# A change to a kernel

A Trainium2 kernel in raw Bass. Each change is traced through the code before it is run; then its result is given, and at the end why.

## The inputs

From the reference program:

~~~python
D_MODEL = 1024
BATCH = 1
SEQ = 1024
DEPTH = 1
N_MIXERS = 4
GROUP_W = D_MODEL // N_MIXERS
D_MIX = N_MIXERS * GROUP_W
NORM_EPS = 1e-6
POOL_WINDOWS = (2, 4, 8, 16)
POOL_CG = GROUP_W // 4
HEAD_DIM = 64
ATT_HEADS = GROUP_W // HEAD_DIM
ATT_KV_HEADS = 2
ATT_WINDOW = 128
ATT_BLOCK = 128
CONV_W = 3
RWKV_HEAD = 64
RWKV_HEADS = GROUP_W // RWKV_HEAD
LORA_W = 32
LORA_A = 32
LORA_V = 32
LORA_G = 64
RWKV_GN_EPS = 64e-5
N_A = GROUP_W
N_B = (ATT_HEADS + 2 * ATT_KV_HEADS) * HEAD_DIM
N_C = 3 * GROUP_W
N_D = 3 * GROUP_W + LORA_W + LORA_A + LORA_G
N_IN = N_A + N_B + N_C + N_D
N_GROUPS = 4
EXP_PER_GROUP = 8
N_EXPERTS = N_GROUPS * EXP_PER_GROUP
TOP_K_IN_GROUP = 2
D_EXPERT = 128
kernel_name = 'hybrid_parallel_heads_hmoe'
~~~

The reference program's inputs, by name, type and shape:

~~~text
x: float32 [1, 1024, 1024]
c: float32 [1, 1024]
w_ada: float32 [1, 1024, 6144]
b_ada: float32 [1, 6144]
norm1_g: float32 [1, 1024]
norm2_g: float32 [1, 1024]
w_in: float32 [1, 1024, 2432]
w_out: float32 [1, 1024, 1024]
pool_w: float32 [1, 4, 64, 64]
pool_scale: float32 [1, 256]
attn_sinks: float32 [1, 4]
conv_w: float32 [1, 3, 256]
rwkv_mu: float32 [1, 896]
rwkv_w0: float32 [1, 256]
rwkv_w2: float32 [1, 32, 256]
rwkv_a0: float32 [1, 256]
rwkv_a2: float32 [1, 32, 256]
rwkv_g2: float32 [1, 64, 256]
rwkv_k_k: float32 [1, 256]
rwkv_k_a: float32 [1, 256]
rwkv_r_k: float32 [1, 256]
rwkv_ln_g: float32 [1, 256]
rwkv_ln_b: float32 [1, 256]
rwkv_v0: float32 [0, 256]
rwkv_v1: float32 [0, 256, 32]
rwkv_v2: float32 [0, 32, 256]
moe_w_grp: float32 [1, 1024, 4]
moe_b_grp: float32 [1, 4]
moe_w_exp: float32 [1, 1024, 32]
moe_b_exp: float32 [1, 32]
moe_w_gate: float32 [1, 32, 1024, 128]
moe_w_up: float32 [1, 32, 1024, 128]
moe_w_down: float32 [1, 32, 128, 1024]
final_g: float32 [1024]
~~~

## The kernel

This version passes the check below. Parts that the changes do not touch are left out, as marked.

~~~python
from contextlib import ExitStack
import numpy as np
import concourse.bass as bass
from concourse import mybir
F32 = mybir.dt.float32
I32 = mybir.dt.int32
U32 = mybir.dt.uint32
ALU = mybir.AluOpType
ACT = mybir.ActivationFunctionType
AX = mybir.AxisListType
ds = bass.ds
P = 128
D = 1024
T = 1024
KD = D // P
NT = T // P
HD = 64
CH = 64
PAD = 16
TW = T + PAD
EPS = 1e-6
GN_EPS = 64e-5
E = 32
# ... lines 24 to 32 left out
B_R, B_K, B_V, B_LORA, B_POOL, B_Q, B_KEY, B_VAL, B_BG, B_CG, B_XI = 0, 2, 4, 6, 7, 9, 11, 12, 13, 15, 17
NB = 19
ORDER = [B_Q, B_Q + 1, B_KEY, B_VAL, B_POOL, B_POOL + 1, *range(B_BG, NB), *range(B_R, B_POOL)]
N_ATT, N_POOL, N_CONV = 4, 6, 12
MIXED = range(N_CONV, NB)
SLOT0 = 5
COL_POOL, COL_ATT, COL_CONV, COL_RWKV = 0, 256, 768, 1536
ZB = 7
R_ADA, R_G1, R_G2, R_MU, R_W0, R_A0, R_KK, R_KA, R_RK, R_LNG, R_LNB, R_PS, R_CW, NR = \
    0, 48, 56, 64, 71, 73, 75, 77, 79, 81, 83, 85, 87, 93
M_SH1, M_SC1, M_GT1, M_SH2, M_SC2, M_GT2 = 0, 8, 16, 24, 32, 40
# ... lines 44 to 48 left out
class Chain:
    def __init__(self, eng, sem):
        self.eng, self.sem, self.base, self.n, self.loop = eng, sem, 0, 0, None
    def at(self):
        return self.base + self.n if self.loop is None else self.loop[0] * self.loop[1] + (self.base + self.n)
    def note(self, ins):
        ins.then_inc(self.sem, 1)
        self.n += 1
    def wait(self):
        self.eng.wait_ge(self.sem, self.at())
    def step(self, ins):
        self.note(ins)
        self.wait()
# ... lines 62 to 67 left out
def build(nc, w, out):
    ctx = ExitStack()
    with ctx:
        def sb(name, shape, dt=F32):
            return ctx.enter_context(nc.sbuf_tensor(name, shape, dt))
        def sem(name):
            return ctx.enter_context(nc.semaphore(name))
        PS = [ctx.enter_context(nc.psum_tensor(f"bank{i}", [P, 512], F32)) for i in range(8)]
        xn2_d = nc.dram_tensor("xn2_d", [T, D], F32, kind="Internal")
        y_d = nc.dram_tensor("y_d", [2 * T, D], F32, kind="Internal")
        REG_P = sb("REG_P", [P, NB * TW])
        REG_W = sb("REG_W", [P, 15360])
        REG_Y = sb("REG_Y", [P, 8192])
        def area(reg, at, *shape):
            n = int(np.prod(shape))
            v = reg[:, at:at + n]
            names = "abcd"[:len(shape)]
            if len(shape) > 1:
                v = v.rearrange(f"p ({' '.join(names)}) -> p {' '.join(names)}", **dict(zip(names, shape)))
            return v, at + n
# ... lines 88 to 95 stand in the diff
        yT = REG_Y[:, :].rearrange("p (k t) -> p k t", k=KD)
        qz, o = area(REG_W, A_ATT, 4, P)
        vs, o = area(REG_W, o, 2 * P)
# ... lines 99 to 101 left out
        ptT, _ = area(REG_Y, 7 * T, 4, 2, P)
        pm1, o = area(REG_Y, 4 * T, TW)
        pm2, o = area(REG_Y, o, TW)
# ... lines 105 to 111 stand in the diff
        Lc, o = area(REG_W, o, 2, W2)
        Lm, o = area(REG_W, o, 2, W2)
# ... lines 114 to 119 left out
        KR, o = area(REG_W, o, 2, 2, W2)
# ... lines 121 to 132 left out
        vt_, o = area(REG_P, o, 2, 4 * HD)
        wk, o = area(REG_P, o, 8, 2, HD)
        uz, o = area(REG_P, o, 8, 2, HD)
        ab, o = area(REG_P, o, 8, 2, HD)
        ak, o = area(REG_P, o, 8, 2, HD)
# ... lines 138 to 144 left out
        wo_b, _ = area(REG_P, NB * TW - 2 * D, 2, D)
# ... lines 146 to 149 left out
        x1, o = area(REG_P, 0, NT, D)
# ... lines 151 to 158 left out
        for reg, at in places:
# ... lines 160 to 169 left out
        fg, o = area(REG_Y, o, D)
# ... lines 171 to 175 left out
        tii, o = area(REG_Y, o, 2, 2 * NT)
        tii = tii.bitcast(I32)
# ... lines 178 to 185 stand in the diff
        for name, shape in (("ga", (NT, GROUPS)), ("gb", (NT, GROUPS)), ("goh", (NT, GROUPS)), ("xm", (NT, E)), ("ky", (NT, E)),
# ... lines 187 to 192 left out
        for name in ("gm", "gi", "gp", "m1", "i1", "m2", "i2", "e2", "q1", "q2", "b1", "b2", "c1", "c2", "g1", "g2"):
# ... lines 194 to 200 stand in the diff
        ones = sb("ones", [P, P])
        msk = sb("msk", [P, 2, CH])
# ... lines 203 to 209 left out
        rc16 = sb("rc16", [P, 2, PAD])
        cnti = sb("cnti", [P, PAD], I32)
        mhalf = sb("mhalf", [P, 8])
        prow = sb("prow", [NR, P])
        pc = sb("pc", [P, NR])
# ... lines 215 to 221 left out
        mod = sb("mod", [P, 48])
        s1 = sb("s1", [P, KD])
        s2 = sb("s2", [P, KD])
# ... lines 225 to 230 stand in the diff
        nm = sb("nm", [P, 4])
# ... lines 232 to 237 left out
        S = sb("S", [P, 5, 2, HD])
# ... lines 239 to 249 left out
        def mskb():
# ... lines 251 to 265 stand in the diff
                 "w_ops w_tok w_tka w_abp w_ab w_akp w_ak w_bl w_x1 w_xp w_xa w_xta w_t1p w_t1 w_x2p w_x2t w_w1p w_w1 w_uzp w_uz "
                 "w_rgp w_G w_re w_pre w_hp w_S w_yp w_y w_mean w_yc w_bonp w_bon w_yT "
                 "wo_ld xr_ld op_ps op_x1 op_xn op_tp op_ta op_td op_lg op_lgd "
# ... lines 269 to 284 stand in the diff
        wo_v = v["w_out"].rearrange("l (k p) n -> (l p) k n", p=P)
# ... lines 286 to 289 left out
        def _(sp):
            def row(n, r, k):
                return sp.dma_start(prow[r:r + k, :], v[n])
            sp.dma_start(cc[:, :], v["c"].rearrange("b (p k) -> (b p) k", k=KD)).then_inc(s["ld_c"], 16)
# ... lines 294 to 312 stand in the diff
                    for n in range(2):
                        c0 = COL_ATT + (b - B_Q + 2 * n) * HD
                        sp.dma_start(win[:, u, :, n * HD:(n + 1) * HD], win_v[:, :, c0:c0 + HD]).then_inc(s_win[u], 16)
# ... lines 316 to 322 left out
                else:
# ... lines 324 to 329 stand in the diff
                h = 64 * (g % 2)
                sp.dma_start(pw[h:h + 64, g // 2, h:h + 64], v["pool_w"][0, g]).then_inc(s["ld_misc"], 16)
            sp.dma_start(lor[0:32, :], v["rwkv_w2"][0]).then_inc(s["ld_misc"], 16)
# ... lines 333 to 341 stand in the diff
            sp.dma_start(wr[:, :, GROUPS:], v["moe_w_exp"].rearrange("l (k p) n -> (l p) k n", p=P)).then_inc(s["ld_misc"], 16)
            for i in range(2):
                sp.dma_start(gtb[:, i], v["b_ada"][:, (2 + 3 * i) * D:(3 + 3 * i) * D].to_broadcast([P, D])).then_inc(s["ld_misc"], 16)
            sp.wait_ge(s["acc_ready"], 4)
            for i in range(2, NB):
                sp.wait_ge(s["proj_ps"], i - 1)
                load_win(i)
                for h in range(2 * (i - 4), 2 * (i - 4) + 2) if 4 <= i < 12 else ():
                    if h >= 2:
                        sp.wait_ge(s["acb_ready"], h - 1)
                    sp.dma_start(adb[:, h % 2], ada_v[:, :, 2048 + h * 256:2304 + h * 256]).then_inc(s_ada[h % 2], 16)
            sp.wait_ge(s["w_go"], 1)
            sp.dma_start(wo_a, wo_v[:, 0:KD - 2]).then_inc(s["wo_ld"], 16)
            sp.dma_start(wo_b, wo_v[:, KD - 2:]).then_inc(s["wo_ld"], 16)
            sp.wait_ge(s["w_yT"], TURNS)
            for j in range(NT):
                sp.dma_start(x1[:, j], xd[j * P:(j + 1) * P, :]).then_inc(s["xr_ld"], 16)
# ... lines 359 to 372 left out
            sp.dma_start(fg, v["final_g"].rearrange("(o n) -> o n", o=1).to_broadcast([P, D])).then_inc(s["xr_ld"], 16)
# ... lines 374 to 382 left out
            with sp.Fori(0, n_ov) as i:
                sp.wait_ge(s["ov_go"], i + 1)
                e = sp.value_load(eid_view(i), min_val=0, max_val=E - 1)
                load_expert(0, e, s["ov_w"])
            sp.wait_ge(s["f_go"], 1)
            for j in range(NT):
                for n in range(2):
# ... lines 390 to 398 stand in the diff
            def keep(o_, in_, pattern, base, cm, op=ALU.is_ge, fill=0.0):
                ch.step(gp.affine_select(out=o_, in_=in_, compare_op=op, fill=fill, base=base, pattern=pattern,
                                         channel_multiplier=cm))
            ch.note(gp.memset(ident[:, :], 0.0))
            ch.note(gp.memset(pw[:, :, :], 0.0))
# ... lines 404 to 414 stand in the diff
                b = 1 << l
                half = lmf[:, l, :].rearrange("p (n h b) -> p n h b", h=2, b=b)[:, :, 1, :]
# ... lines 417 to 434 left out
            for c in range(2):
                ch.step(gp.tensor_copy(rc16[:, c, :], cnti[:, :]))
                for h in range(2):
                    rows = rc16[64 * h:64 * h + 64, c, :]
                    ch.step(gp.tensor_scalar(rows, rows, float(2 << (2 * c + h)), None, ALU.min))
# ... lines 440 to 451 stand in the diff
            gp.wait_ge(s["pad_ready"], 1)
            gp.wait_ge(s["rt_c"], 1)
            ch.step(gp.memset(pm1[:, 0:PAD], 0.0))
            ch.step(gp.memset(pm2[:, 0:PAD], 0.0))
            for c in range(2):
                u = pT[:, B_POOL + c]
                src, dst, steps = u, pm1, 2 + 2 * c
                for n in range(steps):
# ... lines 460 to 467 left out
                    src, dst = dst, (pm2 if dst is pm1 else pm1)
                gp.tensor_tensor(pmd[:, c, :], pmd[:, c, :], u[:, PAD:], ALU.subtract).then_inc(s["pool_d"], 1)
            gp.wait_ge(s["prm_ready"], 1)
            gp.wait_ge(s["proj_act"], N_CONV)
# ... lines 472 to 548 left out
                    gp.sem_inc(s["ov_go"], 1)
            gp.wait_ge(s_sc[0], 16 * E // 2)
            n_ov = gp.value_load(idy[0:1, 0:1], min_val=1, max_val=OVT)
            with gp.Fori(0, n_ov) as i:
# ... lines 553 to 562 left out
                gp.sem_inc(s["ov_go"], 1)
            gp.wait_ge(s_sc[1], 16 * E // 2)
            gp.sem_inc(s["f_go"], 1)
# ... lines 566 to 568 left out
        def _(pe):
            def mm(o_, l, r, start=True, stop=True):
                return pe.matmul(o_, l, r, start=start, stop=stop, skip_group_check=True)
            def columns(out_, sums, n):
# ... lines 573 to 598 stand in the diff
                    pe.wait_ge(s["proj_dve"], done)
# ... lines 600 to 605 stand in the diff
            def scores(nb):
# ... lines 607 to 645 left out
            def sums(nb, gates):
                pe.wait_ge(s["acb_ready"], nb * 2 + 2)
                pe.wait_ge(s["att_v"], nb + 1)
                if gates:
                    last = mm(PS[6][:, :], ones[:, :], acb.rearrange("p a b -> p (a b)"))
# ... lines 651 to 658 stand in the diff
            project(0, 32 * 4, 5, lambda: (flip_probs(0, 0), sums(1, True)))
            def beside(g, u, gates):
# ... lines 661 to 688 left out
            def hb(h):
                return slice(64 * (h % 2), 64 * (h % 2) + 64)
            def cr(c):
                return slice(64 * c, 64 * c + 64)
# ... lines 693 to 721 left out
            def norm_flip(k):
                pe.wait_ge(s["w_nrp"], k)
                pe.transpose(PS[4][0:8, P:2 * P], nrp[:, :], ident[:, :]).then_inc(s["w_nrt"], 1)
# ... lines 725 to 734 left out
            def mean_sums(m):
# ... lines 736 to 738 left out
                mm(PS[5][:, :], bones[:, :], yb.rearrange("p a t -> p (a t)")).then_inc(s["w_mean"], 1)
            def flip_in(bank, src, count):
                for n in range(2):
                    for p in range(2):
                        last = pe.transpose(PS[bank][:, (2 * n + p) * P:(2 * n + p + 1) * P], src(p, slice(n * P, (n + 1) * P)),
# ... lines 744 to 758 stand in the diff
                        last = mm(PS[bank][cr(c), h * wide:(h + 1) * wide], left[cr(c), n * 4 + h, :], right(n * 4 + h, cr(c)))
                last.then_inc(s[done], 1)
            def turn(m):
# ... lines 762 to 821 left out
                for n in range(2):
# ... lines 823 to 844 stand in the diff
                    wait("w_G", 2, c + 1)
                    wait("w_re", 2, c + 1)
                    for n in range(2):
                        for h in range(4):
                            i, at = n * 4 + h, (n * 2 + h // 2) * HD
                            o_ = PS[2 + c][hb(h), at:at + HD]
                            mm(o_, bt[cr(c), n, h * HD:(h + 1) * HD], uz[cr(c), i, 0, :], n == 0 and h < 2, False)
                            last = mm(o_, kt[cr(c), n, h * HD:(h + 1) * HD], vt_[cr(c), n, h * HD:(h + 1) * HD], False, False)
                    last.then_inc(s["w_pre"], 1)
                if more:
                    norm_back(front_norm(m + 1))
                wait("w_pre", 4, 4)
                for n in range(2):
                    for c in range(2):
# ... lines 859 to 861 left out
                        for h in range(4):
                            at = (n * 2 + h // 2) * HD
                            last = mm(PS[2 + c][hb(h), at:at + HD], G[hb(h), n, c, h // 2, :], S[hb(h), i % 5, h // 2, :], False, True)
                        last.then_inc(s["w_hp"], 1)
                        for h in range(4):
                            at = (n * 2 + h // 2) * HD
# ... lines 868 to 962 left out
        def _(act):
            def fn(o_, i_, f=ACT.Copy, **kw):
                return act.activation(o_, i_, f, **kw)
# ... lines 966 to 984 stand in the diff
                    pT[:, ds(blk, 1), PAD:PAD + 512].rearrange("p o t -> p (o t)")
                if blk is None and i in MIXED:
                    b = ORDER[i]
                    fn(dst, PS[2 * par][:, :], scale=om[:, b:b + 1]).then_inc(s["proj_act"], 1)
                else:
                    fn(dst, PS[2 * par][:, :]).then_inc(s["proj_act"], 1)
            def queries(nb):
# ... lines 992 to 994 left out
                at = slice(nb * P + PAD - P * (1 - k0), nb * P + PAD + P) if isinstance(nb, int) else ds(nb * P + (PAD - P), 2 * P)
# ... lines 996 to 1001 left out
                fn(vs[:, k0 * P:], pT[:, B_VAL, at]).then_inc(s["att_q"], 1)
            def values(nb, par):
                k0 = 1 if isinstance(nb, int) and nb == 0 else 0
                act.wait_ge(s["att_vps"], nb + 1)
                fn(vt[:, par, k0:, :], PS[6][:, k0 * P:256].rearrange("p (a b) -> p a b", b=P)).then_inc(s["att_v"], 1)
            def exps(nb, par):
# ... lines 1008 to 1011 left out
                fn(es[:, :], es[:, :], ACT.Exp).then_inc(s["att_p"], 1)
            def flipped(nb):
                k0 = 1 if isinstance(nb, int) and nb == 0 else 0
                act.wait_ge(s["att_tp"], nb + 1)
# ... lines 1016 to 1024 stand in the diff
                queries(n)
                projected(SLOT0 - 1 + n, n)
# ... lines 1027 to 1049 left out
            def squash(m):
# ... lines 1051 to 1058 left out
                for p in range(2):
                    last = fn(sq[:, p], pT[:, B_K + p, PAD + m * W2:PAD + (m + 1) * W2], ACT.Square,
                              scale=pc[:, R_KK + p:R_KK + p + 1])
                last.then_inc(s["w_sq"], 1)
            def rates(m):
                for i, (dst, done) in enumerate(((lw, "w_th"), (aa, "w_tha"))):
                    act.wait_ge(s["w_lora"], 3 * m + i + 1)
                    for p in range(2):
                        last = fn(dst[:, p], PS[6 + i][:, p * W2:(p + 1) * W2], ACT.Tanh, scale=0.5,
                                  bias=hp[:, 2 * i + p:2 * i + p + 1])
# ... lines 1069 to 1080 left out
            def turn(m):
# ... lines 1082 to 1116 left out
                for i in range(4):
                    n, c = i // 2, i % 2
                    wait("w_hp", 4, i + 1)
                    for p in range(2):
                        at = (n * 2 + p) * HD
# ... lines 1122 to 1134 left out
            def modulated(dst, j, count, tr, done, bank=4):
                act.wait_ge(s[tr], count)
                for k in range(4):
                    last = fn(dst[:, k, :], PS[bank][:, k * P:(k + 1) * P], ACT.Identity, scale=s2[:, k:k + 1],
                              bias=mod[:, M_SH2 + k:M_SH2 + k + 1])
# ... lines 1140 to 1154 left out
            def hidden(e, par, pre="m_", free=True):
# ... lines 1156 to 1158 left out
                fn(th[:, par, :], PS[2 + par][:, 0:P], ACT.Tanh, scale=0.5).then_inc(s[pre + "th"], 1)
# ... lines 1160 to 1168 left out
                hidden(i + E, 0, free=False)
# ... lines 1170 to 1177 stand in the diff
            tt, ts, stt = dve.tensor_tensor, dve.tensor_scalar, dve.scalar_tensor_tensor
# ... lines 1179 to 1182 left out
            ch.step(ts(ct[:, :], ct[:, :], 0.5, 0.5, ALU.mult, ALU.add))
            ch.step(tt(cc[:, :], cc[:, :], ct[:, :], ALU.mult))
# ... lines 1185 to 1209 stand in the diff
            ch.note(ts(hp[:, 0:4], pc[:, R_W0:R_W0 + 4], 0.5, None, ALU.mult))
            ch.note(ts(hp[:, 4:6], pc[:, R_KA:R_KA + 2], 0.5, None, ALU.mult))
            ch.note(ts(hp[:, 6:8], pc[:, R_KA:R_KA + 2], -0.5, 1.0, ALU.mult, ALU.add))
# ... lines 1213 to 1230 stand in the diff
                    pT[:, ds(blk, 1), PAD + 512:PAD + 1024].rearrange("p o t -> p (o t)")
                if blk is not None or i not in MIXED:
                    dve.tensor_copy(dst, PS[2 * par + 1][:, :]).then_inc(s["proj_dve"], 1)
# ... lines 1234 to 1237 left out
                dve.wait_ge(s["proj_act"], i + 1)
                lo, hi = pT[:, b, PAD + 1:PAD + 513], pT[:, b, PAD + 513:PAD + T]
                stt(lo, PS[2 * par][:, :], mu, lo, ALU.mult, ALU.add)
                stt(hi, PS[2 * par + 1][:, 0:511], mu, hi, ALU.mult, ALU.add).then_inc(s["proj_dve"], 1)
# ... lines 1242 to 1245 left out
            def softmax(nb, par):
# ... lines 1247 to 1256 left out
                ts(nm[:, :], mx[:, :], -1.0, None, ALU.mult).then_inc(s["att_nm"], 1)
# ... lines 1258 to 1263 left out
            def flipped(nb):
                k0 = 1 if isinstance(nb, int) and nb == 0 else 0
# ... lines 1266 to 1278 stand in the diff
                if not isinstance(n, int) or n >= 1:
                    dve.wait_ge(s["mod2_ps"], n)
                for par in range(2):
                    dve.wait_ge(s_ada[par], loads)
                    summed(acb[:, par], adb[:, par], "acb_ready")
            def gate_columns(n):
                dve.wait_ge(s["mod2_ps"], n + 1)
                dst = gtb[:, n // 6, (n % 2) * 512:(n % 2 + 1) * 512]
                tt(dst, dst, PS[6][:, :], ALU.add).then_inc(s["mod2_ready"], 1)
            def mod_columns(n):
                dve.wait_ge(s["mod2_ps"], n + 1)
                tt(mod[:, ds(n * 4 + 16, 4)], PS[6][:, 0:4], pc[:, ds(n * 4 + 16, 4)], ALU.add).then_inc(s["mod2_ready"], 1)
# ... lines 1291 to 1509 left out
            ch.step(dve.tensor_reduce(q["gp"], rt["gb"], AX.X, ALU.add))
# ... lines 1511 to 1534 left out
            def step(f):
                for n, side in enumerate(sides):
                    ch.note(f(n, *side))
                ch.wait()
# ... lines 1539 to 1577 left out
            def hidden(e, par, pre="m_", free=True):
# ... lines 1579 to 1582 left out
                stt(ac[:, par, :], a1[:, par, :], 0.5, PS[2 + par][:, P:2 * P], ALU.mult, ALU.mult).then_inc(s[pre + "act"], 1)
            def result(e, par, pre="m_", free=None):
                dve.wait_ge(s[pre + "dn"], e + 1)
                if free is not None:
                    dve.wait_ge(s_sc[par], free)
# ... lines 1588 to 1592 left out
            for e in range(E):
                if e + 1 < E:
                    modulated(xt[:, (e + 1) % 2], e + 2, "m_tx", "m_xd", 1)
                hidden(e, e % 2, free=e >= 2)
# ... lines 1597 to 1608 stand in the diff
                dve.wait_ge(s_w[j], 48 * (E // RING) + 32)
# ... lines 1610 to 1622 stand in the diff
def kernel(**inputs):
# ... lines 1624 to 1637 left out
~~~

## The check

Each version is built for the chip and then run in the instruction-level simulator with its race detector on. The run must end, and the outputs must be finite and agree with the reference within bounds. A version can fail by a data race, a semaphore race, a deadlock, NaN or inf, wrong values, a read of memory that it has not written, or a refusal by the build. The simulator fills memory that was never written with NaN and refuses most reads of bytes that still belong to an earlier tile. The race detector takes semaphore waits and drains, with what follows from them, as order. Queue order serves between TensorE's matmuls and transposes, except in the row-tile case below; on another engine it does not order a compute instruction's write after an earlier compute instruction's read, whatever the distance. It also counts as data races, when nothing orders them, two engines on one PSUM bank and 32-partition quadrant, reads included; two matmuls from different row tiles of one tiling mode into one bank and quadrant; and two Pool instructions in which different Q7 cores both read or both write the same 16 partitions, the cores being counted from each operand's start partition. A wait on an engine's compute instruction covers its earlier compute instructions. Most reads of SBUF or PSUM bytes last written under another tensor's name are refused, padding included.

## Change 1, to the kernel above

~~~diff
--- before.py
+++ after.py
@@ -88,8 +88,8 @@
         pT = REG_P[:, :].rearrange("p (b t) -> p b t", b=NB)
         hT, o = area(REG_W, 0, KD, T)
         A_ATT = o
-        xin, o = area(REG_W, o, 2, D)
-        xn, o = area(REG_W, o, 2, D)
+        xsq, o = area(REG_W, o, 2, D)
+        xin, _ = area(REG_Y, 0, NT, D)
         A_WIN = 15360 - 2 * KD * P
         win, _ = area(REG_W, A_WIN, 2, KD, P)
         ada, _ = area(REG_P, 0, 4, KD, 512)
@@ -105,7 +105,12 @@
         acb, o = area(REG_Y, o, 2, 256)
         assert o <= 7 * T
         adb, _ = area(REG_P, 0, 2, KD, 256)
-        acc, _ = area(REG_Y, 0, 4, 512)
+        acc, o = area(REG_P, 4 * KD * 512, 4, 512)
+        mskf, o = area(REG_P, o, 2, P)
+        lmf, o = area(REG_P, o, 6, P)
+        disti, o = area(REG_P, o, 2 * P)
+        disti = disti.bitcast(I32)
+        assert o <= NB * TW
         pmd = yT[:, 0:2, :]
         W2 = 2 * P
         lw, o = area(REG_W, 0, 2, W2)
@@ -178,8 +183,6 @@
         rowf, o = area(REG_Y, o, 2 * NT)
         gatef, o = area(REG_Y, o, 2 * NT)
         assert o <= 8192 - D
-        disti, _ = area(REG_W, 0, 2 * P)
-        disti = disti.bitcast(I32)
         cmp_, _ = area(REG_Y, 2 * D + 2 * NT * CAP, E * OVT)
         o = NT * D + 3 * SLOT
         rt = {"cmp": cmp_}
@@ -194,7 +197,6 @@
             small[name], o = area(REG_P, o, NT)
         assert o <= NB * TW
         yab = [area(REG_W, j * 2 * D, 2, D)[0] for j in range(NT - 1)] + [area(REG_P, NT * D, 2, D)[0]]
-        fo, _ = area(REG_P, NT * D + 2 * D, 2, D)
         ident = sb("ident", [P, P])
         bones = sb("bones", [P, P])
         tri = sb("tri", [P, P])
@@ -225,6 +227,8 @@
         hp = sb("hp", [P, 8])
         brk = sb("brk", [P, 2, P])
         gtb = sb("gtb", [P, 2, D])
+        diag = sb("diag", [P, 2, P])
+        b0 = sb("b0", [P, 2])
         ss = sb("ss", [P, 2])
         rs = sb("rs", [P, 2])
         mx = sb("mx", [P, 4])
@@ -251,15 +255,13 @@
             return msk[:, :, :].rearrange("p a t -> p (a t)").unsqueeze(1).to_broadcast([P, 4, 2 * CH])
         def identb(n):
             return identq[:, :].unsqueeze(1).to_broadcast([P, n, CH])
-        mskf, o = area(REG_Y, 2 * T, 2, P)
-        lmf, _ = area(REG_Y, o, 6, P)
         v = {n: w[n] for n in w}
         xd = v["x"].rearrange("b t d -> (b t) d")
         outd = out.rearrange("b t d -> (b t) d")
         names = ("ld_c ld_prm ld_misc const_ready sel_ready chain_pool chain_dve  "
                  "prm_t prm_ready silu_t mod1_ps mod1_ready mod2_ps mod2_ready "
-                 "ss_ready ms_ready rstd_ready xn_ready hT_tr hT_act hT_dve "
-                 "proj_ps proj_act proj_dve pad_ready acc_ready acb_ready "
+                 "ss_ready ms_ready rstd_ready xn_ready hT_tr hT_act hT_dve sh_ps sh_ready b0_ready "
+                 "proj_k proj_ps proj_act proj_dve pad_ready acc_ready acb_ready "
                  "att_q att_qk att_vps att_v  att_nm att_p att_pn att_tp att_tpa att_tpd att_o att_y "
                  "pool_d pool_ps pool_y conv_y  "
                  "w_go w_tanh w_lora w_th w_tha w_sg w_gg w_L w_exp w_sq w_ss w_nrm w_nrp w_nrt w_nrT w_nrb w_nbu "
@@ -269,16 +271,16 @@
                  "rt_pos  rt_hot rt_tab rt_ld rt_n "
                  " m_tx m_xa m_xd m_gu m_th m_act m_dn m_yd "
                  "ov_w ov_g ov_sc "
-                 "rt_c rt_e1 rt_e2 rt_oh f_go ov_go att_zero f_x2 f_o").split()
+                 "rt_c rt_e1 rt_e2 rt_oh f_go ov_go f_x2 f_o").split()
         s = {n: sem(n) for n in names}
         s_ada = [sem(f"ld_ada{i}") for i in range(4)]
-        s_x = [sem(f"ld_x{i}") for i in range(2)]
+        s_x = [sem(f"ld_x{i}") for i in range(NT // 2)]
         s_win = [sem(f"ld_win{i}") for i in range(2)]
         s_w = [sem(f"ld_expert{i}") for i in range(RING)]
         s_gx = [sem(f"gathered{i}") for i in range(2)]
         s_sc = [sem(f"scattered{i}") for i in range(2)]
         s_st = [sem(f"st_xn2_{i}") for i in range(2)]
-        s_fo = [sem(f"st_out{i}") for i in range(2)]
+        s_fo = sem("st_out")
         block = ctx.enter_context(nc.Block())
         ada_v = v["w_ada"].rearrange("l (p k) n -> (l p) k n", k=KD)
         win_v = v["w_in"].rearrange("l (k p) n -> (l p) k n", p=P)
@@ -294,19 +296,19 @@
             def load_ada(b):
                 sp.dma_start(ada[:, b], ada_v[:, :, b * 512:(b + 1) * 512]).then_inc(s_ada[b], 16)
             def load_x(j):
-                sp.dma_start(xin[:, j % 2], xd[j * P:(j + 1) * P, :]).then_inc(s_x[j % 2], 16)
+                sp.dma_start(xin[:, 2 * j:2 * j + 2], xd[2 * j * P:2 * (j + 1) * P, :].rearrange("(n p) d -> p n d", p=P))                    .then_inc(s_x[j], 16)
             load_x(0)
-            load_ada(0)
+            load_ada(2)
             load_x(1)
-            load_ada(1)
             rows = [("b_ada", R_ADA, 48), ("norm1_g", R_G1, 8), ("norm2_g", R_G2, 8), ("rwkv_mu", R_MU, 7),
                     ("rwkv_w0", R_W0, 2), ("rwkv_a0", R_A0, 2), ("rwkv_k_k", R_KK, 2), ("rwkv_k_a", R_KA, 2),
                     ("rwkv_r_k", R_RK, 2), ("rwkv_ln_g", R_LNG, 2), ("rwkv_ln_b", R_LNB, 2), ("pool_scale", R_PS, 2)]
             for name, r, k in rows:
                 sp.dma_start(prow[r:r + k, :], v[name].rearrange("l (r n) -> (l r) n", n=P)).then_inc(s["ld_prm"], 16)
             sp.dma_start(prow[R_CW:R_CW + 6, :], v["conv_w"].rearrange("l c (r n) -> (l c r) n", n=P)).then_inc(s["ld_prm"], 16)
-            load_ada(2)
             load_ada(3)
+            load_x(2)
+            load_x(3)
             def load_win(i):
                 b, u = ORDER[i], i % 2
                 if B_Q <= b < B_KEY:
@@ -324,6 +326,8 @@
                     c0 = COL_CONV + (b - B_BG) * P
                 sp.dma_start(win[:, u], win_v[:, :, c0:c0 + P]).then_inc(s_win[u], 32)
             load_win(0)
+            load_ada(0)
+            load_ada(1)
             load_win(1)
             sp.wait_ge(s["const_ready"], 1)
             for g in range(4):
@@ -333,9 +337,6 @@
             sp.dma_start(lor[32:64, :], v["rwkv_a2"][0]).then_inc(s["ld_misc"], 16)
             sp.dma_start(lor[64:128, :], v["rwkv_g2"][0]).then_inc(s["ld_misc"], 16)
             sp.dma_start(sink[:, :], v["attn_sinks"].to_broadcast([P, 4])).then_inc(s["ld_misc"], 16)
-            for j in range(2, NT):
-                sp.wait_ge(s["xn_ready"], j - 1)
-                load_x(j)
             sp.dma_start(rbias[:, 0:GROUPS], v["moe_b_grp"].to_broadcast([P, GROUPS])).then_inc(s["ld_misc"], 16)
             sp.dma_start(rbias[:, GROUPS:], v["moe_b_exp"].to_broadcast([P, E])).then_inc(s["ld_misc"], 16)
             sp.dma_start(wr[:, :, 0:GROUPS], v["moe_w_grp"].rearrange("l (k p) n -> (l p) k n", p=P)).then_inc(s["ld_misc"], 16)
@@ -390,9 +391,8 @@
                     sp.dma_start(yab[j][:, n], y_d[n * T + j * P:n * T + (j + 1) * P, :]).then_inc(s_w[j], 16)
             for j in range(NT):
                 sp.wait_ge(s["f_o"], j + 1)
-                sp.dma_start(outd[j * P:(j + 1) * P, :], fo[:, j % 2]).then_inc(s_fo[j % 2], 16)
-            for n in range(2):
-                sp.wait_ge(s_fo[n], 16 * NT // 2)
+                sp.dma_start(outd[j * P:(j + 1) * P, :], yab[j][:, 0]).then_inc(s_fo, 16)
+            sp.wait_ge(s_fo, 16 * NT)
         @block.gpsimd
         def _(gp):
             ch = Chain(gp, s["chain_pool"])
@@ -404,11 +404,19 @@
             ch.note(gp.memset(bones[:, :], 0.0))
             ch.step(gp.memset(ones[:, :], 1.0))
             keep(ident[:, :], ident[:, :], [[-1, P]], 0, 1, ALU.not_equal, 1.0)
+            ch.note(gp.memset(bones[0:64, 0:64], 1.0))
+            ch.step(gp.memset(bones[64:P, 64:P], 1.0))
             gp.memset(mhalf[:, :], -0.5).then_inc(s["const_ready"], 1)
+            gp.wait_ge(s["const_ready"], 1)
+            def power(out_, in_, n, ready, done, count):
+                gp.wait_ge(s[ready], count)
+                gp.tensor_tensor(out_, in_, mhalf[:, 0:n], ALU.pow).then_inc(s[done], 1)
+            def rstd(j):
+                power(rs[:, j % 2:j % 2 + 1], ss[:, j % 2:j % 2 + 1], 1, "ms_ready", "rstd_ready", j + 1)
+            for j in range(NT):
+                rstd(j)
             keep(tri[:, :], ones[:, :], [[1, P]], -1, -1)
             keep(mskf[:, 1, :], ones[:, :], [[1, P]], 0, -1)
-            ch.note(gp.memset(bones[0:64, 0:64], 1.0))
-            ch.step(gp.memset(bones[64:P, 64:P], 1.0))
             ch.step(gp.tensor_copy(mskf[:, 0, :], tri[:, :]))
             ch.step(gp.memset(lmf, 0.0))
             for l in range(6):
@@ -440,12 +448,7 @@
             gp.memset(S[:, 0], 0.0)
             ch.note(gp.iota(out_row[:, :], pattern=[[P, 2 * NT]], base=0, channel_multiplier=1))
             gp.memset(tbl[:, :, :], OOB).then_inc(s["sel_ready"], 1)
-            def power(out_, in_, n, ready, done, count):
-                gp.wait_ge(s[ready], count)
-                gp.tensor_tensor(out_, in_, mhalf[:, 0:n], ALU.pow).then_inc(s[done], 1)
-            for j in range(NT):
-                power(rs[:, j % 2:j % 2 + 1], ss[:, j % 2:j % 2 + 1], 1, "ms_ready", "rstd_ready", j + 1)
-            gp.wait_ge(s["acc_ready"], 4)
+            gp.wait_ge(s["sh_ps"], 1)
             gp.memset(pT[:, ZB:, 0:PAD], 0.0).then_inc(s["pad_ready"], 1)
             gp.wait_ge(s["proj_act"], N_POOL)
             gp.wait_ge(s["proj_dve"], N_POOL)
@@ -573,26 +576,59 @@
                 for q in range(n):
                     last = mm(out_[:, q:q + 1], sums[:, q * P:(q + 1) * P], ones[:, 0:1])
                 return last
-            pe.wait_ge(s["sel_ready"], 1)
-            pe.wait_ge(s["ld_prm"], 16 * 13)
-            pe.transpose(PS[7][:, 0:NR], prow[:, :], ident[0:NR, 0:NR]).then_inc(s["prm_t"], 1)
-            for b in range(4):
-                pe.wait_ge(s["acc_ready"], b + 1)
-                last = columns(PS[6][:, 4 * b:4 * b + 4], acc[:, b], 4)
-            last.then_inc(s["mod1_ps"], 1)
-            for j in range(NT):
+            def x_columns(j):
                 pe.wait_ge(s["xn_ready"], j + 1)
                 if j >= 2:
                     pe.wait_ge(s["hT_act"], j - 1)
                     pe.wait_ge(s["hT_dve"], j - 1)
                 for k in range(KD):
-                    last = pe.transpose(PS[2 * (j % 2) + k // 4][:, (k % 4) * P:(k % 4 + 1) * P],
-                                        xn[:, j % 2, k * P:(k + 1) * P], ident[:, :])
+                    last = mm(PS[2 * (j % 2) + k // 4][:, (k % 4) * P:(k % 4 + 1) * P], xin[:, j, k * P:(k + 1) * P],
+                              diag[:, j % 2, :])
                 last.then_inc(s["hT_tr"], 1)
-            pe.wait_ge(s["hT_act"], NT)
-            pe.wait_ge(s["hT_dve"], NT)
-            pe.wait_ge(s["mod1_ready"], 1)
-            def project(par, loads, done, mid=None):
+            pe.wait_ge(s["const_ready"], 1)
+            for j in range(4):
+                x_columns(j)
+            pe.wait_ge(s["ld_prm"], 16 * 13)
+            pe.transpose(PS[7][:, 0:NR], prow[:, :], ident[0:NR, 0:NR]).then_inc(s["prm_t"], 1)
+            pe.wait_ge(s["acc_ready"], 1)
+            columns(PS[6][:, 8:12], acc[:, 2], 4)
+            x_columns(4)
+            x_columns(5)
+            pe.wait_ge(s["acc_ready"], 2)
+            columns(PS[6][:, 12:16], acc[:, 3], 4).then_inc(s["mod1_ps"], 1)
+            x_columns(6)
+            x_columns(7)
+            def first_block():
+                pe.wait_ge(s_win[0], 32)
+                pe.wait_ge(s["hT_act"], NT)
+                pe.wait_ge(s["hT_dve"], NT)
+                for k in range(KD):
+                    pe.wait_ge(s["hT_act" if k % 2 else "hT_dve"], NT + k // 2 + 1)
+                    for h in range(2):
+                        last = mm(PS[h][:, :], win[:, 0, k, :], hT[:, k, h * 512:(h + 1) * 512], k == 0, k == KD - 1)
+                    last.then_inc(s["proj_k"], 1)
+            def shift_columns():
+                for b in range(2):
+                    pe.wait_ge(s["acc_ready"], b + 3)
+                    last = columns(PS[7][:, 4 * b:4 * b + 4], acc[:, b], 4)
+                last.then_inc(s["sh_ps"], 1)
+            def shifted_out(i):
+                pe.wait_ge(s["sh_ready"], 1)
+                for k in range(KD):
+                    last = mm(PS[6][:, i:i + 1], win[:, i, k, :], mod[:, M_SH1 + k:M_SH1 + k + 1], k == 0, k == KD - 1)
+                last.then_inc(s["proj_ps"], 1)
+            def second_block():
+                pe.wait_ge(s_win[1], 32)
+                for k in range(KD):
+                    if k == KD // 2:
+                        shift_columns()
+                    if k == KD - 1:
+                        shifted_out(0)
+                    for h in range(2):
+                        last = mm(PS[2 + h][:, :], win[:, 1, k, :], hT[:, k, h * 512:(h + 1) * 512], k == 0, k == KD - 1)
+                    last.then_inc(s["proj_k"], 1)
+                shifted_out(1)
+            def project(par, loads, done, mid=None, shifted=False):
                 pe.wait_ge(s_win[par], loads)
                 if done is not None:
                     pe.wait_ge(s["proj_act"], done)
@@ -600,6 +636,8 @@
                 for k in range(KD):
                     if k == KD // 2 and mid is not None:
                         mid()
+                    if shifted:
+                        pe.wait_ge(s["hT_act" if k % 2 else "hT_dve"], NT + KD // 2 + k // 2 + 1)
                     for h in range(2):
                         last = mm(PS[2 * par + h][:, :], win[:, par, k, :], hT[:, k, h * 512:(h + 1) * 512], k == 0, k == KD - 1)
                 last.then_inc(s["proj_ps"], 1)
@@ -651,8 +689,11 @@
                 else:
                     last = columns(PS[6][:, 0:4], acb.rearrange("p a b -> p (a b)"), 4)
                 last.then_inc(s["mod2_ps"], 1)
-            for i in range(SLOT0):
-                project(i % 2, 32 * (i // 2 + 1), i - 1 if i >= 2 else None)
+            first_block()
+            second_block()
+            for i in range(2, SLOT0):
+                project(i % 2, 32 * (i // 2 + 1), i - 1, shifted=i == 2)
+            pe.wait_ge(s["sel_ready"], 1)
             scores(0)
             project(1, 32 * 3, 4, lambda: sums(0, True))
             scores(1)
@@ -744,15 +785,15 @@
                                             ident[:, :])
                 last.then_inc(s["w_tok"], 1)
             def pairs(left, m, done):
-                for q in range(2):
-                    for n in range(2):
-                        for hh in range(2):
-                            for c in range(2):
-                                h, tk = 2 * hh + q, slice(n * P + CH * c, n * P + CH * c + CH)
-                                at = (n * 2 + hh) * P
-                                last = mm(PS[q][cr(c), at:at + P].rearrange("p (a t) -> p a t", a=2),
-                                          left[hb(h), hh, tk], KR[hb(h), hh, :, tk])
-                    last.then_inc(s[done], 1)
+                for n in range(2):
+                    for hh in range(2):
+                        at = (n * 2 + hh) * P
+                        for c, q in ((0, 0), (1, 1), (1, 0), (0, 1)):
+                            h, tk = 2 * hh + q, slice(n * P + CH * c, n * P + CH * c + CH)
+                            last = mm(PS[q][cr(c), at:at + P].rearrange("p (a t) -> p a t", a=2),
+                                      left[hb(h), hh, tk], KR[hb(h), hh, :, tk])
+                            if n == 1 and hh == 1 and (c, q) in ((1, 0), (0, 1)):
+                                last.then_inc(s[done], 1)
             def blocks(bank, n, left, right, done, wide=HD):
                 for h in range(4):
                     for c in range(2):
@@ -823,22 +864,30 @@
                     wait("w_xta", 10, 8 + n + 1)
                     blocks(n, n, xT, lambda i, r: wk[r, i].rearrange("p a d -> p (a d)"), "w_uzp", P)
                 wait("w_uz", 2, 2)
-                for c in range(2):
-                    for n in range(2):
-                        for h in range(4):
-                            i, at = n * 4 + h, (n * 2 + h // 2) * HD
-                            mm(PS[2 + c][hb(h), at:at + HD], uz[cr(c), i, 1, :], ab[cr(c), i, 1, :])
+                quads = ((0, 0), (1, 1), (0, 1), (1, 0))
+                for n in range(2):
+                    for hh in range(2):
+                        at = (n * 2 + hh) * HD
+                        for c, q in quads:
+                            h, i = 2 * hh + q, n * 4 + 2 * hh + q
                             last = mm(PS[2 + c][hb(h), 256 + at:256 + at + HD], uz[cr(c), i, 1, :],
                                       bt[cr(c), n, h * HD:(h + 1) * HD])
-                    last.then_inc(s["w_rgp"], 1)
-                for c in range(2):
-                    for n in range(2):
-                        for h in range(4):
-                            i, at = n * 4 + h, (n * 2 + h // 2) * HD
-                            o_ = PS[c][hb(h), at:at + HD]
-                            mm(o_, uz[cr(c), i, 0, :], ab[cr(c), i, 1, :], n == 0 and h < 2, False)
-                            last = mm(o_, vt_[cr(c), n, h * HD:(h + 1) * HD], ak[cr(c), i, 1, :], False, False)
-                    last.then_inc(s["w_pre"], 1)
+                        for c, q in quads:
+                            h, i = 2 * hh + q, n * 4 + 2 * hh + q
+                            last = mm(PS[2 + c][hb(h), at:at + HD], uz[cr(c), i, 1, :], ab[cr(c), i, 1, :])
+                            if n == 1 and hh == 1 and (c, q) in quads[2:]:
+                                last.then_inc(s["w_rgp"], 1)
+                for n in range(2):
+                    for hh in range(2):
+                        at = (n * 2 + hh) * HD
+                        for c, q in quads:
+                            h, i = 2 * hh + q, n * 4 + 2 * hh + q
+                            mm(PS[c][hb(h), at:at + HD], uz[cr(c), i, 0, :], ab[cr(c), i, 1, :], n == 0 and hh == 0, False)
+                        for c, q in quads:
+                            h, i = 2 * hh + q, n * 4 + 2 * hh + q
+                            last = mm(PS[c][hb(h), at:at + HD], vt_[cr(c), n, h * HD:(h + 1) * HD], ak[cr(c), i, 1, :], False, False)
+                            if n == 1 and hh == 1 and (c, q) in quads[2:]:
+                                last.then_inc(s["w_pre"], 1)
                 if more:
                     norm_flip(front_norm(m + 1))
                 for c in range(2):
@@ -966,19 +1015,26 @@
             act.wait_ge(s["ld_c"], 16)
             fn(ct[:, :], cc[:, :], ACT.Tanh, scale=0.5).then_inc(s["silu_t"], 1)
             def square(j):
-                act.wait_ge(s_x[j % 2], 16 * (j // 2 + 1))
-                fn(xn[:, j % 2], xin[:, j % 2], ACT.Square, accum_out=ss[:, j % 2:j % 2 + 1]).then_inc(s["ss_ready"], 1)
+                act.wait_ge(s_x[j // 2], 16)
+                if j >= 2:
+                    act.wait_ge(s["rstd_ready"], j - 1)
+                fn(xsq[:, j % 2], xin[:, j], ACT.Square, accum_out=ss[:, j % 2:j % 2 + 1]).then_inc(s["ss_ready"], 1)
             square(0)
             square(1)
-            act.wait_ge(s["mod1_ready"], 1)
             for j in range(NT):
-                act.wait_ge(s["hT_tr"], j + 1)
-                for k in range(4):
-                    last = fn(hT[:, k, j * P:(j + 1) * P], PS[2 * (j % 2)][:, k * P:(k + 1) * P], ACT.Identity,
-                              scale=s1[:, k:k + 1], bias=mod[:, M_SH1 + k:M_SH1 + k + 1])
-                last.then_inc(s["hT_act"], 1)
                 if j + 2 < NT:
                     square(j + 2)
+                act.wait_ge(s["hT_tr"], j + 1)
+                fn(hT[:, 0:4, j * P:(j + 1) * P], PS[2 * (j % 2)][:, :].rearrange("p (k t) -> p k t", k=4)).then_inc(s["hT_act"], 1)
+            act.wait_ge(s["mod1_ready"], 1)
+            act.wait_ge(s["hT_act"], NT)
+            act.wait_ge(s["hT_dve"], NT)
+            for k in range(1, KD, 2):
+                fn(hT[:, k], hT[:, k], scale=s1[:, k:k + 1]).then_inc(s["hT_act"], 1)
+            act.wait_ge(s["sh_ready"], 1)
+            for k in range(1, KD, 2):
+                act.wait_ge(s["proj_k"], KD + k + 1)
+                fn(hT[:, k], hT[:, k], ACT.Identity, bias=mod[:, M_SH1 + k:M_SH1 + k + 1]).then_inc(s["hT_act"], 1)
             def projected(i, par, blk=None):
                 act.wait_ge(s["proj_ps"], i + 1)
                 dst = pT[:, ORDER[i], PAD:PAD + 512] if blk is None else \
@@ -1016,9 +1072,11 @@
                 fn(ptT[:, 0:2, k0:, :], PS[4][:, :].rearrange("p (h a b) -> p h a b", h=2, b=P)[:, :, k0:, :])\
                     .then_inc(s["att_tpa"], 1)
             act.wait_ge(s["pad_ready"], 1)
-            for i in range(N_ATT):
+            for i in range(2):
+                act.wait_ge(s["b0_ready"], i + 1)
+                fn(pT[:, ORDER[i], PAD:PAD + 512], PS[2 * i][:, :], ACT.Identity, bias=b0[:, i:i + 1]).then_inc(s["proj_act"], 1)
+            for i in range(2, N_ATT):
                 projected(i, i % 2)
-            act.wait_ge(s["att_zero"], 1)
             act.wait_ge(s["proj_dve"], N_ATT)
             act.wait_ge(s["proj_act"], N_ATT)
             for n in range(2):
@@ -1170,8 +1228,8 @@
             for j in range(NT):
                 act.wait_ge(s["f_x2"], j + 1)
                 if j >= 2:
-                    act.wait_ge(s_fo[j % 2], 16 * (j // 2))
-                fn(fo[:, j % 2], x1[:, j], ACT.Square, accum_out=ss[:, j % 2:j % 2 + 1]).then_inc(s["ss_ready"], 1)
+                    act.wait_ge(s["rstd_ready"], 2 * NT + j - 1)
+                fn(yab[j][:, 1], x1[:, j], ACT.Square, accum_out=ss[:, j % 2:j % 2 + 1]).then_inc(s["ss_ready"], 1)
         @block.vector
         def _(dve):
             ch = Chain(dve, s["chain_dve"])
@@ -1185,25 +1243,35 @@
             def mean_square(j, phase):
                 dve.wait_ge(s["ss_ready"], phase * NT + j + 1)
                 ts(ss[:, j % 2:j % 2 + 1], ss[:, j % 2:j % 2 + 1], 1.0 / D, EPS, ALU.mult, ALU.add).then_inc(s["ms_ready"], 1)
-            def normed(j):
+            def scaled(j):
                 mean_square(j, 0)
                 dve.wait_ge(s["rstd_ready"], j + 1)
-                dve.wait_ge(s_x[j % 2], 16 * (j // 2 + 1))
-                ts(xn[:, j % 2], xin[:, j % 2], rs[:, j % 2:j % 2 + 1], None, ALU.mult).then_inc(s["xn_ready"], 1)
-            def summed(dst, src, done):
+                if j >= 2:
+                    dve.wait_ge(s["hT_tr"], j - 1)
+                ts(diag[:, j % 2], ident[:, :], rs[:, j % 2:j % 2 + 1], None, ALU.mult).then_inc(s["xn_ready"], 1)
+            def columns(j):
+                dve.wait_ge(s["hT_tr"], j + 1)
+                dve.tensor_copy(hT[:, 4:8, j * P:(j + 1) * P], PS[2 * (j % 2) + 1][:, :].rearrange("p (k t) -> p k t", k=4))\
+                    .then_inc(s["hT_dve"], 1)
+            def summed(dst, src, done, beside=()):
                 ch.step(ts(dst, src[:, 0], cc[:, 0:1], None, ALU.mult))
                 for k in range(1, KD):
+                    for at, f in beside:
+                        if at == k:
+                            f()
                     last = stt(dst, src[:, k], cc[:, k:k + 1], dst, ALU.mult, ALU.add)
                     if k < KD - 1:
                         ch.step(last)
                 last.then_inc(s[done], 1)
-            for b in range(4):
-                dve.wait_ge(s_ada[b], 16)
-                summed(acc[:, b], ada[:, b], "acc_ready")
-            dve.wait_ge(s["sel_ready"], 1)
-            dve.reciprocal(rc16[:, :, :], rc16[:, :, :]).then_inc(s["rt_c"], 1)
-            normed(0)
-            normed(1)
+            dve.wait_ge(s["const_ready"], 1)
+            scaled(0)
+            scaled(1)
+            columns(0)
+            columns(1)
+            dve.wait_ge(s_ada[2], 16)
+            summed(acc[:, 2], ada[:, 2], "acc_ready", [(4, lambda: scaled(2)), (6, lambda: scaled(3))])
+            columns(2)
+            columns(3)
             dve.wait_ge(s["prm_t"], 1)
             dve.tensor_copy(pc[:, :], PS[7][:, 0:NR]).then_inc(s["prm_ready"], 1)
             dve.wait_ge(s["prm_ready"], 1)
@@ -1213,18 +1281,36 @@
             ch.note(ts(om[:, :], pc[:, R_MU:R_MU + ZB], -1.0, 1.0, ALU.mult, ALU.add))
             for p in range(2):
                 ch.note(ts(brk[:, p, :], bones[:, :], pc[:, R_RK + p:R_RK + p + 1], None, ALU.mult))
+            dve.wait_ge(s_ada[3], 16)
+            summed(acc[:, 3], ada[:, 3], "acc_ready", [(4, lambda: scaled(4)), (6, lambda: scaled(5))])
+            columns(4)
+            columns(5)
+            scaled(6)
+            scaled(7)
+            columns(6)
             dve.wait_ge(s["mod1_ps"], 1)
-            ch.step(tt(mod[:, 0:16], PS[6][:, 0:16], pc[:, 0:16], ALU.add))
+            ch.step(tt(mod[:, 8:16], PS[6][:, 8:16], pc[:, 8:16], ALU.add))
             stt(s1[:, :], mod[:, M_SC1:M_SC1 + 8], 1.0, pc[:, R_G1:R_G1 + 8], ALU.add, ALU.mult).then_inc(s["mod1_ready"], 1)
+            columns(7)
             dve.wait_ge(s["mod1_ready"], 1)
-            for j in range(NT):
-                dve.wait_ge(s["hT_tr"], j + 1)
-                for k in range(4, KD):
-                    last = ts(hT[:, k, j * P:(j + 1) * P], PS[2 * (j % 2) + 1][:, (k - 4) * P:(k - 3) * P],
-                              s1[:, k:k + 1], mod[:, M_SH1 + k:M_SH1 + k + 1], ALU.mult, ALU.add)
-                last.then_inc(s["hT_dve"], 1)
-                if j + 2 < NT:
-                    normed(j + 2)
+            dve.wait_ge(s["hT_act"], NT)
+            dve.wait_ge(s["hT_dve"], NT)
+            for k in range(0, KD, 2):
+                ts(hT[:, k], hT[:, k], s1[:, k:k + 1], None, ALU.mult).then_inc(s["hT_dve"], 1)
+            for b in range(2):
+                dve.wait_ge(s_ada[b], 16)
+                summed(acc[:, b], ada[:, b], "acc_ready")
+            dve.wait_ge(s["sh_ps"], 1)
+            tt(mod[:, 0:8], PS[7][:, 0:8], pc[:, 0:8], ALU.add).then_inc(s["sh_ready"], 1)
+            dve.wait_ge(s["sh_ready"], 1)
+            for k in range(0, KD, 2):
+                dve.wait_ge(s["proj_k"], KD + k + 1)
+                ts(hT[:, k], hT[:, k], mod[:, M_SH1 + k:M_SH1 + k + 1], None, ALU.add).then_inc(s["hT_dve"], 1)
+            for n in range(2):
+                dve.wait_ge(s["proj_ps"], n + 1)
+                dve.tensor_copy(b0[:, n:n + 1], PS[6][:, n:n + 1]).then_inc(s["b0_ready"], 1)
+            dve.wait_ge(s["sel_ready"], 1)
+            dve.reciprocal(rc16[:, :, :], rc16[:, :, :]).then_inc(s["rt_c"], 1)
             def projected(i, par, blk=None):
                 dve.wait_ge(s["proj_ps"], i + 1)
                 dst = pT[:, ORDER[i], PAD + 512:PAD + 1024] if blk is None else \
@@ -1266,13 +1352,16 @@
                 dve.wait_ge(s["att_tp"], nb + 1)
                 dve.tensor_copy(ptT[:, 2:4, k0:, :], PS[5][:, :].rearrange("p (h a b) -> p h a b", h=2, b=P)[:, :, k0:, :])\
                     .then_inc(s["att_tpd"], 1)
-            dve.wait_ge(s["xn_ready"], NT)
+            dve.wait_ge(s["ss_ready"], NT)
             dve.wait_ge(s["hT_tr"], NT)
             dve.memset(ptT[:, :, 0, :], 0.0)
             dve.memset(vt[:, 0, 0, :], 0.0)
-            dve.memset(qz, 0.0).then_inc(s["att_zero"], 1)
+            dve.memset(qz, 0.0)
             dve.wait_ge(s["pad_ready"], 1)
-            for i in range(N_ATT):
+            for i in range(2):
+                dve.wait_ge(s["b0_ready"], i + 1)
+                ts(pT[:, ORDER[i], PAD + 512:PAD + 1024], PS[2 * i + 1][:, :], b0[:, i:i + 1], None, ALU.add).then_inc(s["proj_dve"], 1)
+            for i in range(2, N_ATT):
                 projected(i, i % 2)
             dve.wait_ge(s["ld_misc"], 16 * 14)
             def half_blocks(n, loads):
@@ -1597,12 +1686,12 @@
                 if e >= 1:
                     result(e - 1, (e - 1) % 2, free=16 * ((e - 1) // 2) if e >= 3 else None)
             result(E - 1, (E - 1) % 2, free=16 * ((E - 1) // 2))
-            dve.wait_ge(s_sc[0], 16 * E // 2)
             n_ov = dve.value_load(idy[0:1, 0:1], min_val=1, max_val=OVT)
             with dve.Fori(0, n_ov) as i:
                 ch.enter(i, 1)
                 modulated(xt[:, 0], i + (E + 1), "m_tx", "m_xd", 1)
                 hidden(i + E, 0, free=False)
+                dve.wait_ge(s_sc[0], 16 * E // 2)
                 result(i + E, 0)
             dve.wait_ge(s["xr_ld"], 16 * (NT + 1))
             def sums(j):
@@ -1610,13 +1699,14 @@
                 ch.step(tt(x1[:, j], x1[:, j], yab[j][:, 0], ALU.add))
                 tt(x1[:, j], x1[:, j], yab[j][:, 1], ALU.add).then_inc(s["f_x2"], 1)
             sums(0)
+            sums(1)
             for j in range(NT):
-                if j + 1 < NT:
-                    sums(j + 1)
                 mean_square(j, 2)
+                if j + 2 < NT:
+                    sums(j + 2)
                 dve.wait_ge(s["rstd_ready"], 2 * NT + j + 1)
                 dve.wait_ge(s["f_x2"], j + 1)
-                stt(fo[:, j % 2], x1[:, j], rs[:, j % 2:j % 2 + 1], fg, ALU.mult, ALU.mult).then_inc(s["f_o"], 1)
+                stt(yab[j][:, 0], x1[:, j], rs[:, j % 2:j % 2 + 1], fg, ALU.mult, ALU.mult).then_inc(s["f_o"], 1)
 _INS = ["x", "c", "w_ada", "b_ada", "norm1_g", "norm2_g", "w_in", "w_out", "pool_w", "pool_scale", "attn_sinks", "conv_w",
         "rwkv_mu", "rwkv_w0", "rwkv_w2", "rwkv_a0", "rwkv_a2", "rwkv_g2", "rwkv_k_k", "rwkv_k_a", "rwkv_r_k", "rwkv_ln_g",
         "rwkv_ln_b", "moe_w_grp", "moe_b_grp", "moe_w_exp", "moe_b_exp", "moe_w_gate", "moe_w_up", "moe_w_down", "final_g"]
~~~

### Trace

1. Hunks in order.
   - Areas: `xsq` goes to REG_W, `xin` (NT, D) to all of REG_Y. `acc`, `mskf`, `lmf`, `disti` go to REG_P from 16384. `fo` goes. `diag`, `b0` are new.
   - Semaphores: `sh_ps sh_ready b0_ready proj_k` are added, `att_zero` removed, `s_x` has 4, `s_fo` is one.
   - SP: x loads in pairs, ada order 2, 3, 0, 1, output from `yab[j][:,0]`.
   - Pool: rstd work comes early, pad memset waits `sh_ps`.
   - PE: x columns by matmul with `diag`; `first_block`, `second_block`, `shift_columns`, `shifted_out`; loops of `pairs` and of the w_rgp/w_pre parts reordered.
   - ACT and DVE: hT copied, scaled in place, shifted in place; bias `b0` for blocks 0 and 1; final norm into `yab`.

2. Space in REG_P: 16384 + 2048 = 18432, + 256 = 18688, + 768 = 19456, + 256 = 19712. NB * TW = 19760, so `assert o <= NB * TW` holds.

3. Does the pad memset hit live scratch? `pT[:, ZB:, 0:PAD]` touches 16640 and 17680 (acc) and 18720 (lmf). `gp.wait_ge(s["sh_ps"], 1)` follows the last PE read of acc. Pool's own earlier lmf work precedes the `ch.step` in the rc16 loop, whose wait covers it. Readers of mskf, lmf and disti in lines 417 to 434 are left out.

4. The x pipeline, j = 0: `square(0)` waits `s_x[0]` 16, ss_ready 1, mean_square, ms_ready 1, rstd 1, diag[0], xn_ready 1, PE into banks 0 and 1. The product is xin block transposed times diag, the scaled transpose.
   j = 2: `square(2)` overwrites ss[:,0] after rstd_ready 1. rs[:,0] is rewritten after ms_ready 3, which covers the diag read for j = 0. diag[0] is rewritten after hT_tr 1. PE reuses banks 0 and 1 after hT_act 1 and hT_dve 1.
   j = 7: square(7) waits rstd_ready 6, diag[1] waits hT_tr 6, banks 2 and 3 wait hT counts 6. No cycle: scaled(2) sits in the first `summed`, and ACT issues square(2) before its hT copies.
   `ident` is ready by const_ready.

5. acc order: acc[2] gives acc_ready 1, acc[3] gives 2, acc[0] 3, acc[1] 4. PE waits 1, 2, then `b + 3`, which match. PS[7] held the parameter transpose, but acc_ready 3 comes after the DVE copy to `pc`. PS[6] columns 8:16 are read by DVE after mod1_ps, and sh_ready later orders that before shifted_out.

6. In-place scaling: odd k on ACT, even k on DVE, all after NT of both. first_block waits NT + k//2 + 1: k = 0 is hT_dve 9, k = 7 is hT_act 12. Matches. Shift of k waits proj_k KD + k + 1, so k = 6 needs 15 and k = 7 needs 16, after both unshifted blocks used that row. project(2) waits 8 + 4 + k//2 + 1. Matches.

7. How do PE and DVE share PS[6] around `shifted_out`? PE in second_block: at k = 7 `shifted_out(0)` writes PS[6][:, 0:1] and raises `proj_ps` to 1. Then come two matmuls into PS[2] and PS[3], then `shifted_out(1)` writes PS[6][:, 1:2].
   The waits of `shifted_out(1)` are only `pe.wait_ge(s["sh_ready"], 1)`, already met, for sh_ready comes from the DVE add before the shifts.
   DVE: after the shift for k = 6 (proj_k 15, reached before shifted_out(0)), `dve.wait_ge(s["proj_ps"], n + 1)` with n = 0 passes at 1, and `tensor_copy(b0[:, 0:1], PS[6][:, 0:1])` reads the bank.
   Does anything make PE hold shifted_out(1) until that copy? `b0_ready` is waited for only by ACT and DVE; PE's next wait that reaches it is project(2)'s proj_act 1, after shifted_out(1). Nothing in the other direction either: the copy asks for 1, not 2.
   So a DVE read and PE writes meet in bank 6, all four quadrants, unordered. Disjoint columns do not help: the Trainium skill's PSUM page says two engines collide by bank and quadrant, not by address, and that the hardware does not arbitrate.

8. The has_written side of the same place: the first matmul of shifted_out(1) clears bits of bank 6, but column 0 is complete, so its data stays. Values would be right; only the access order is wrong.

9. qz without att_zero: the memset precedes DVE's proj_dve increments, and ACT waits proj_dve 4, which covers it. ptT at 7168 overlays xin[7]; ss_ready NT and hT_tr NT close that.

10. `pairs`: bank q takes only row tile q. Bank 0's last is (1,0), bank 1's (0,1), each with an increment in that order. The quads loops: bank 2 + c or c takes only row tile c; c = 0 ends with (0,1), c = 1 with (1,0). Increment counts stay 2. Start flags fall on n = 0, hh = 0 for each q, as h < 2 did.

11. Final norm: `yab[j][:,1]` is overwritten by ACT after f_x2, which covers both sums. stt into `yab[j][:,0]` waits f_x2 j + 1. ss reuse waits rstd_ready 2NT + j - 1. s_fo totals 16 * NT = 128. Sound. The s_sc[0] wait still stands before the overflow result.

12. Weighing: no deadlock was found in the printed waits, operands are legal, and values follow the algebra. The one fault is step 7, and it is present on every schedule since the missing order does not depend on timing. The forecast is that the race detector reports PS[6] between DVE's b0 copy of column 0 and PE's shifted_out(1).

Verdict before the run: it fails with a data race (chance of passing: 6 in 100).

### Result

The version failed with a data race.

~~~text
PsumBankConflict: PSUM bank conflict (core 0): DVE READ(bank6) and the earlier PE WRITE(bank6) both use PSUM bank 6, partitions 0-31, and nothing orders them: the earlier instruction is PE instruction #128 and engine DVE is only synchronized with PE instructions through #119.
Prior Instruction I-1224 :  PE Matmult out=[dt.float32@bank6_set+1:[[512, 128], [1, 1]]] in=[dt.float32@mod_set+6:[[48, 128], [1, 1]], dt.float32@REG_W_set+15104:[[15360, 128], [1, 128]]] start_tensor_calc=False stop_tensor_calc=False tile_size=(128, 128) tile_position=(0, 0) 
Current Instruction I-6618 : DVE TensorCopy wait:S[proj_ps]>=1 out=[dt.float32@b0_set:[[2, 128], [1, 1]]] in=[dt.float32@bank6_set:[[512, 128], [1, 1]]]  update:S[b0_ready]++1
~~~

## Trying a fix

Step 7 found this fault. I-1224 is `shifted_out(1)` at k = 6: `mod_set+6`, and win at 13312 + 1024 + 768 = 15104, into `bank6_set+1`. I-6618 is the DVE copy of column 0, which waits only for `proj_ps` 1. PE needs a wait for `b0_ready` 1 between them.

~~~diff
--- before.py
+++ after.py
@@ -628,4 +628,5 @@
                         last = mm(PS[2 + h][:, :], win[:, 1, k, :], hT[:, k, h * 512:(h + 1) * 512], k == 0, k == KD - 1)
                     last.then_inc(s["proj_k"], 1)
+                pe.wait_ge(s["b0_ready"], 1)
                 shifted_out(1)
             def project(par, loads, done, mid=None, shifted=False):
~~~

`b0_ready` 1 marks the end of the column 0 copy, so PE writes column 1 only afterwards; the second copy already waits for `proj_ps` 2. No cycle arises: the DVE shifts need at most `proj_k` 15, raised before `shifted_out(0)`, and the first copy needs `proj_ps` 1, raised by it. No count changes. What remains is a later fault that this one hid, chiefly in the reordered loops or moved scratch, where left-out lines matter. Chance of passing: 82 in 100.

The patched version passed the check.

The pass bears out the missing order, and the patch cures it: the copy of column 0 now ends before PE writes column 1; the patched version was not run on a chip. It gives up the freedom of `shifted_out(1)` to run beside that copy and the DVE shifts before it. DVE could instead wait for `proj_ps` 2 before both copies. The other hunks passed together, none tested alone.

## Why change 1 failed

The deciding rule is the check's own: two engines on one bank and quadrant conflict, reads included. The Trainium skill's PSUM page states the same for a chip. Before the change there was no `shifted_out`: PE's sums in bank 6 were complete at `mod1_ps`, and DVE read them only after it.

A run on hardware could go wrong too: per that page a real overlap raises PSUM_COLLISION and readers mostly get wrong data. Whether the two overlap in time there was not tested.

The trace in hindsight. The forecast was right, and step 7 decided it. Recounted: 16384 + 2048 + 256 + 768 + 256 = 19712 against 19760; `s_fo` 128; hT waits 9, 12 and `proj_k` 15, 16 hold. Step 3 left open the readers of mskf, lmf and disti in left-out lines. The pass of the patched version settles, for the simulator, the doubts about scratch under the pad memset, the reordered `pairs` and quads loops, and the dropped `att_zero`, since the patch leaves those lines alone.

To carry over. When two small matmul results share a PSUM bank and quadrant and a consumer on another engine is released after the first, check that the second producer waits for that read or that the read waits for the second result, or give the second result another bank or quadrant; separate columns do not separate the accesses.
